# A change to a kernel

A Trainium2 kernel in raw Bass for eight cores. Each change is traced through the code before it is run; then its result is given, and at the end why.

## The inputs

From the reference program:

~~~python
D_MODEL = 1024
BATCH = 32
SEQ = 2048
DEPTH = 1
HEAD_DIM = 64
ROPE_THETA = 10000.0
BAND_BLOCK = 128
A_Q_HEADS = 8
A_KV_HEADS = 2
A_REP = A_Q_HEADS // A_KV_HEADS
A_WINDOW = 128
B_Q_HEADS = 8
B_KV_HEADS = 2
B_REP = B_Q_HEADS // B_KV_HEADS
CMP_BLOCK = 32
CMP_STRIDE = 16
CMP_HIDDEN = 256
SLC_BLOCK = 64
SLC_TOP_N = 16
B_WINDOW = 512
FFN_HIDDEN = ((-(-8 * D_MODEL // 3) + 255) // 256) * 256
ALPHA = (2 * DEPTH) ** 0.25
BETA = (8 * DEPTH) ** -0.25
LN_EPS = 1e-5
NEG = -1e30
BIG = 1e9
A_Q = A_Q_HEADS * HEAD_DIM
A_KV = A_KV_HEADS * HEAD_DIM
B_Q = B_Q_HEADS * HEAD_DIM
B_KV = B_KV_HEADS * HEAD_DIM
N_NSA_GATES = 3 * B_Q_HEADS
SPLIT_SIZES = (A_Q, A_KV, A_KV, B_Q, B_KV, B_KV, B_KV, B_KV, B_KV, B_KV, N_NSA_GATES, 2 * D_MODEL)
D_IN = A_Q + 2 * A_KV + B_Q + 6 * B_KV + N_NSA_GATES + 2 * D_MODEL
kernel_name = "hybrid_swa_sink_nsa_gated_deepnorm"
def setup_inputs(seed: int = 0) -> dict:
    key = jax.random.key(seed)
    ks = jax.random.split(key, 24)
    L = DEPTH
    def nrm(k, shape, scale):
        return jax.random.normal(k, shape, jnp.float32) * scale
    fan_c = CMP_BLOCK * HEAD_DIM
    return {
        "x": nrm(ks[0], (BATCH, SEQ, D_MODEL), 1.0),
        "w_in": nrm(ks[1], (L, D_MODEL, D_IN), D_MODEL ** -0.5),
        "sinks": nrm(ks[2], (L, A_Q_HEADS), 0.5),
        "cmp_pe_k": nrm(ks[3], (L, CMP_BLOCK, HEAD_DIM), 0.1),
        "cmp_w1_k": nrm(ks[4], (L, fan_c, CMP_HIDDEN), fan_c ** -0.5),
        "cmp_b1_k": nrm(ks[5], (L, CMP_HIDDEN), 0.01),
        "cmp_w2_k": nrm(ks[6], (L, CMP_HIDDEN, HEAD_DIM), CMP_HIDDEN ** -0.5),
        "cmp_pe_v": nrm(ks[7], (L, CMP_BLOCK, HEAD_DIM), 0.1),
        "cmp_w1_v": nrm(ks[8], (L, fan_c, CMP_HIDDEN), fan_c ** -0.5),
        "cmp_b1_v": nrm(ks[9], (L, CMP_HIDDEN), 0.01),
        "cmp_w2_v": nrm(ks[10], (L, CMP_HIDDEN, HEAD_DIM), CMP_HIDDEN ** -0.5),
        "w_proj_a": nrm(ks[11], (L, A_Q, D_MODEL), A_Q ** -0.5),
        "w_proj_b": nrm(ks[12], (L, B_Q, D_MODEL), B_Q ** -0.5),
        "w_out": nrm(ks[13], (L, D_MODEL, D_MODEL), BETA * D_MODEL ** -0.5),
        "ln1_g": 1.0 + nrm(ks[14], (L, D_MODEL), 0.01),
        "ln1_b": nrm(ks[15], (L, D_MODEL), 0.01),
        "w_gate": nrm(ks[16], (L, D_MODEL, FFN_HIDDEN), D_MODEL ** -0.5),
        "w_up": nrm(ks[17], (L, D_MODEL, FFN_HIDDEN), D_MODEL ** -0.5),
        "w_down": nrm(ks[18], (L, FFN_HIDDEN, D_MODEL), BETA * FFN_HIDDEN ** -0.5),
        "ln2_g": 1.0 + nrm(ks[19], (L, D_MODEL), 0.01),
        "ln2_b": nrm(ks[20], (L, D_MODEL), 0.01),
    }
~~~

## The kernel

This version passes the check below. Parts that the changes do not touch are left out, as marked.

~~~python
import numpy as np
from contextlib import ExitStack
import concourse.bass as bass
import concourse.mybir as mybir
from concourse.bass_utils import run_bass_kernel_spmd
F32 = mybir.dt.float32
BF16 = mybir.dt.bfloat16
AF = mybir.ActivationFunctionType
ALU = mybir.AluOpType
D = 1024
S = 2048
NT = 16
# ... lines 13 to 52 left out
    for qt in range(16):
# ... lines 54 to 63 left out
    tt = (np.arange(8, NT)[None, :, None] * 128 + np.arange(128)[:, None, None])
# ... lines 65 to 117 left out
    for kv in ("k", "v"):
# ... lines 119 to 130 left out
W_KC, W_VC, W_K1, W_KW, W_QA, W_QB, W_GM, W_P, W_G, W_U = 0, 1, 2, 4, 5, 9, 13, 29, 37, 59
# ... lines 132 to 164 left out
M_PT = 163520
# ... lines 166 to 169 left out
M_OT = 178176
# ... lines 171 to 175 left out
        self.handle = handle
# ... lines 177 to 179 left out
    def mark(self, *key, by=1):
        self.n += by
        self.marks[key] = self.n
        return by
    def at(self, *key):
        if self.known is None:
            return 0
        return self.known[key]
class Engine:
# ... lines 189 to 191 left out
    def wait_ge(self, sem, value):
        if value > self.passed.get(id(sem), 0):
            self.q.wait_ge(sem.handle, value)
            self.passed[id(sem)] = value
def bf(ap):
    return ap.bitcast(BF16)
def block_units(c, g):
    q0 = 4 * c
    units = [("c", g, q0, 0)]
    for qt in range(q0, q0 + 4):
        units += [("a", g, qt, kt) for kt in (qt - 1, qt) if kt >= 0]
    for qt in range(q0, q0 + 4):
# ... lines 204 to 206 left out
        own = [kt for kt in range(lo, qt) if kt != qt - 4]
        units += [("w", g, qt, kt) for kt in own]
        if qt >= 4:
            units.append(("w", g, qt, qt - 4))
        units.append(("w", g, qt, qt))
        units += [("s", g, qt, kt) for kt in range(qt + 1)]
    return units
class Plan:
    RINGS = {"z": 2, "t": 3, "o": 4, "row": 3, "hb": 2}
    def __init__(self):
        self.pe = []
        self.table = {"act": [], "dve": [], "pool": [], "sp": []}
        self.bank = {}
        self.before = {}
# ... lines 221 to 226 stand in the diff
        self.t_user = []
        self.row_user = []
        self.rset, self.set_of, self.o_of, self.z_of = [], {}, {}, {}
        self.done = {}
# ... lines 231 to 236 left out
        self.solo = True
        self.ptr = 0
# ... lines 239 to 241 left out
        self.y_ready = 0.0
# ... lines 243 to 249 left out
    def push(self, eng, t, *step):
        self.table[eng].append((t, 0, step))
        if eng == "act":
            self.act_t += 0.65
    def take(self, ring, ready):
        i = self.count[ring]
        self.count[ring] += 1
        return i, max(ready, self.rel.get((ring, i - self.RINGS[ring]), 0.0))
    def claim(self, item, b):
        self.bank[item] = b
        if self.user[b] is None:
            self.first[b] = item
            self.before.setdefault(item, [])
# ... lines 263 to 280 stand in the diff
        self.w_first.append(block not in self.w_seen)
        self.w_seen.setdefault(block, j)
        self.w_last.append(items[-1])
        for it in items:
            self.w_of.setdefault(it, []).append(j)
    def kv(self, kv, tc):
        it = ("kv", kv, tc)
        e = self.dense(it, 1.75)
# ... lines 289 to 292 left out
    def half(self, n, h, st):
        tj, st = self.take("t", st)
        self.t_user.append(("ro", n, h))
        self.push("dve", st, "rope", n, h, tj)
        d = st + (1.45 if self.rset[n][0] != "kw" else 1.6)
# ... lines 298 to 306 left out
    def rope_set(self, kind, k, tc):
        n = len(self.rset)
# ... lines 309 to 317 stand in the diff
                zi, sz = self.take("z", ends[h] + 0.2)
                self.z_of[n, h] = zi
                self.push("act", sz, "zq", n, h, zi)
                self.push("sp", sz + 0.85, "qd", n, h, zi)
                self.rel["z", zi] = sz + 3.6
                st = max(st, sz + 0.75)
        d = self.half(n, 0, st)
        self.free(a, d)
        if kind != "kw":
# ... lines 327 to 338 stand in the diff
        self.push("dve", e + 0.1, "cb", kv, hc)
        st = max(e + 0.4, self.rel.get(("gel", hc), 0.0))
        self.push("act", st, "gx", kv, hc)
        self.free(it, st + 0.5)
        self.push("dve", st + 0.5, "gel", kv, hc)
        self.push("act", st + 1.7, "gs", kv, hc)
        self.push("dve", st + 2.3, "h1", kv, hc)
        self.rel["gel", hc] = st + 2.8
    def comp_out(self):
        e = self.dense(("kcmp",), 0.4, self.rel["gel", 1])
        self.push("act", e + 0.2, "kcmp")
        self.free(("kcmp",), e + 4.2)
        for g in range(2):
            e = self.dense(("cva", g), 0.3)
            self.push("dve", e + 0.2, "cva", g)
            self.free(("cva", g), e + 0.6)
    def merge(self, c, fc):
        for x in sorted(self.later):
            if x[1][0] == "otr" and x[1][3] // 4 <= c:
                self.later.remove(x)
                self.transpose(*x)
        self.use(W_GM + fc, [("g", c, fc, 0)])
        self.use(W_P + fc, [("p", c, fc, 0), ("p", c, fc, 1)])
        self.use(W_GM + 8 + fc, [("g", c, fc, 1)])
        tj, ready = self.take("t", 0.0)
# ... lines 364 to 377 stand in the diff
    def row(self, what, tt, t):
        ri, rs = self.take("row", max(0.0, t - 12.0))
        self.row_user.append((what, tt))
# ... lines 381 to 389 left out
    def c2(self, tt):
# ... lines 391 to 400 stand in the diff
        self.push("sp", t, "hst", tt, ri)
# ... lines 402 to 407 stand in the diff
        self.rel["hb", self.h_slot[tt]] = e
# ... lines 409 to 414 stand in the diff
        for tc in range(2):
            g, u = ("gu", p, hc, tc, 0), ("gu", p, hc, tc, 1)
            e = self.dense(g, 1.75, self.hT_at if hc == 0 else 0.0)
# ... lines 418 to 420 left out
            e = self.dense(u, 1.75)
# ... lines 422 to 426 left out
    def down(self, tt):
        ri, ready = self.row("hrow", tt, self.t)
        for ch in range(2):
            it = ("dn", tt, ch)
            e = self.dense(it, 4.8, self.act_ready - 4.0)
# ... lines 432 to 434 left out
        t = self.norm(2, tt, ri, sd + 0.9)
# ... lines 436 to 453 stand in the diff
        for u in self.pairs[i]:
            kind, g, qt, kt = u
            if kind == "s" and qt >= 8 or kind == "w" and (kt == qt or kt == qt - 4) and qt >= 8:
                if ("aug", g, qt) not in self.done:
                    self.emit_until(("aug", g, qt))
                after = max(after, self.aug_ready[g, qt])
            dur += 0.3 if kt == qt or kind == "a" else 0.23
        it = ("S", i)
        a = 2 * (i % 2)
# ... lines 463 to 469 stand in the diff
            if kind == "c":
# ... lines 471 to 474 left out
            elif kt == qt and kind in "as":
                self.stage_free["b" if kind == "s" else "a", qt % 2] = t0 + dur + 0.1
                if kind == "a" and qt % 4 < 2:
                    self.push("dve", t0 + dur + 0.2, "stA", g, qt + 2)
        self.t = t0 + dur
        self.done[it] = self.t
        st = max(self.t + 0.15, self.act_t)
        self.table["act"].append((st, 0, ("exp", i)))
        self.act_t = st + 1.05
        self.exp_end[i] = st + 1.05
        self.drained[a] = self.drained[a + 1] = st + 1.05
    def value_product(self, i):
# ... lines 487 to 489 left out
        for u in self.pairs[i]:
            kind, g, qt, kt = u
# ... lines 492 to 494 left out
            if kt == k0:
                self.run += 1
# ... lines 497 to 503 stand in the diff
            kind, g, qt, kt = u
            if kind != "c" and kt != qt:
# ... lines 506 to 508 left out
            if kind == "a":
                self.push("dve", t, "da", g, qt)
                self.drained[b] = t + 1.2
                self.later.append((t + 1.4, ("otr", "a", g, qt)))
            elif kind == "c":
                self.push("dve", t, "dc", g, qt)
                self.drained[b] = t + (1.5 if qt < 8 else 2.6)
                if qt >= 8:
                    self.later.append((t + 5.0, ("aug", g, qt)))
            else:
                self.push("dve", t, "db", g, qt, kind)
                self.drained[b] = t + 1.2
# ... lines 521 to 529 left out
        while item not in self.done:
# ... lines 531 to 541 left out
    def make(self):
# ... lines 543 to 545 left out
        self.solo, self.ptr = False, 0
        n0 = 0
        for c in range(4):
            for g in range(2):
# ... lines 550 to 565 stand in the diff
        n = len(self.pairs)
        self.value_product(n - 2)
        self.value_product(n - 1)
        while self.later:
            x = min(self.later)
# ... lines 571 to 627 stand in the diff
        T = self.T = self.t
        for b in range(8):
            self.before[self.first[b]].append((-1, self.user[b]))
        n = len(self.w_block)
        for j in range(n):
            t = self.done[self.w_last[j - 6]] - (T if j < 6 else 0.0)
            self.table["sp"].append((t + 0.1, 0, ("w", j)))
            self.table["pool"].append((t + 0.1, 0, ("w", j)))
            if self.w_first[j]:
                self.table["sp"].append((t + 6.0, 0, ("ws", j)))
        for c in range(4):
            t = self.done["gu", c // 2, NHC - 1, 1, 1] - T + 0.2 + 0.1 * c
            self.table["pool"].append((t, 0, ("xT", c)))
        ends = {}
        for n, (kind, k, tc) in enumerate(self.rset):
# ... lines 643 to 648 left out
        for n, (kind, k, tc) in enumerate(self.rset):
# ... lines 650 to 663 left out
        t = self.done["c2", 15, 1]
# ... lines 665 to 667 left out
        for eng, rows in self.table.items():
            out = []
            for i, (t, d, step) in enumerate(rows):
# ... lines 671 to 674 left out
                out.append((t, i, d, step))
            self.table[eng] = [(d, step) for t, i, d, step in sorted(out, key=lambda r: r[:2])]
    @staticmethod
# ... lines 678 to 684 stand in the diff
        "a_const", "a_z", "a_kc", "a_v", "a_gx", "a_gs", "a_kcmp", "a_exp", "a_tg", "a_hbf", "a_hT", "a_silu",
# ... lines 686 to 707 left out
        self.plan = Plan()
# ... lines 709 to 712 left out
    def at(self, name, off, shape, dt):
        return self.nc.alloc_sbuf_tensor_at(name, list(shape), dt, offset=self.base + off)
# ... lines 715 to 746 left out
    def place(self):
        at = self.at
# ... lines 749 to 759 left out
        self.tt = [at("t%d" % i, M_T + 4096 * i, [128, 2, 512], F32) for i in range(3)]
# ... lines 761 to 763 left out
        self.Ksl = at("Ksl", M_KS, [128, 2, S], BF16)
        self.Kwa = at("Kwa", M_KW, [128, 2, S], BF16)
        self.V = at("V", M_V, [128, 6, NT, 65], BF16)
        self.gates = at("gates", M_G, [128, NT, 24], F32)
# ... lines 768 to 774 stand in the diff
        self.acc = [at("acc%d" % i, M_ACC + 1024 * i, [128, 256], F32) for i in range(2)]
# ... lines 776 to 782 stand in the diff
        self.w1 = [at("w1k", M_WOUT, [128, 16, 256], BF16), at("w1v", M_WOUT + 8192, [128, 16, 256], BF16)]
# ... lines 784 to 786 left out
        for sq in range(-1, self.nseq + 1):
# ... lines 788 to 790 left out
    def back(self, sq, i, n, ring):
        q, r = divmod(sq * n + i - ring, n)
        return (q, r) if q >= 0 else None
    def slot(self, sq, i, n, ring):
        return (sq * n + i) % ring
# ... lines 796 to 809 left out
    def pe_bank_free(self, pe, sq, item):
        s = self.sems
        for d, it in self.plan.before[item]:
            q = sq + d
            if q < 0:
                continue
            k = it[0]
            if k == "kv":
                pe.wait_ge(s["a_kc"], s["a_kc"].at(q, it[1], it[2]))
            elif k == "r":
                pe.wait_ge(s["v_t"], s["v_t"].at(q, it[1], 0 if self.plan.rset[it[1]][0] == "kw" else 1))
            elif k == "v":
                pe.wait_ge(s["a_v"], s["a_v"].at(q, it[1]))
            elif k == "c1":
                pe.wait_ge(s["a_gx"], s["a_gx"].at(q, it[1], it[2]))
            elif k == "kcmp":
                pe.wait_ge(s["a_kcmp"], s["a_kcmp"].at(q))
            elif k == "cva":
                pe.wait_ge(s["v_cva"], s["v_cva"].at(q, it[1]))
            elif k == "g":
                pe.wait_ge(s["a_tg"], s["a_tg"].at(q, it[1], it[2], it[3]))
            elif k == "p":
                pe.wait_ge(s["v_tm"], s["v_tm"].at(q, it[1], it[2], it[3]))
            elif k == "c2":
                pe.wait_ge(s["v_pre"], s["v_pre"].at(q, 1, it[1], it[2]))
            elif k == "dn":
                pe.wait_ge(s["v_pre"], s["v_pre"].at(q, 2, it[1], it[2]))
            elif k == "htr":
                pe.wait_ge(s["a_hT"], s["a_hT"].at(q, it[1]))
            elif k in ("otr", "aug"):
                pe.wait_ge(s["v_tr"], s["v_tr"].at(q, it))
            elif k == "S":
                pe.wait_ge(s["a_exp"], s["a_exp"].at(q, it[1]))
            elif k == "gu" and it[4] == 0:
                pe.wait_ge(s["a_silu"], s["a_silu"].at(q, it[1], it[2], it[3]))
            elif k == "gu":
                pe.wait_ge(s["v_act"], s["v_act"].at(q, it[1], it[2], it[3]))
            elif it[1] == "a":
                pe.wait_ge(s["v_otok"], s["v_otok"].at(q, it[2], it[3]))
            elif it[1] == "c":
                pe.wait_ge(s["v_acc"], s["v_acc"].at(q, it[2], it[3]))
            else:
                pe.wait_ge(s["v_tmp"], s["v_tmp"].at(q, it[1], it[2], it[3]))
# ... lines 853 to 883 left out
    def wait_block_free(self, eng, sq, j):
# ... lines 885 to 888 left out
        eng.wait_ge(s["p_dense"], s["p_dense"].at(b[0], self.plan.w_last[b[1]]))
# ... lines 890 to 892 left out
    def pool_input(self, pool, sq, c):
# ... lines 894 to 897 left out
        if sq > 0:
            pool.wait_ge(s["p_dense"], s["p_dense"].at(sq - 1, ("gu", c // 2, NHC - 1, 1, 1)))
# ... lines 900 to 905 left out
    def pool_step(self, pool, sq, step):
# ... lines 907 to 917 left out
        elif k == "wv":
            if sq == 0:
                g.dma_start(out=self.wv[:], in_=dr["wv"]).then_inc(s["d_cast_wv"].handle, s["d_cast_wv"].mark(sq, by=16))
        elif k == "eblk":
            if sq > 0:
                pool.wait_ge(s["p_dense"], s["p_dense"].at(sq - 1, self.last_down(sq - 1)))
            for i in range(2):
                g.dma_start(out=self.Ksl[64:96, i, :], in_=dr["eblk"]).then_inc(s["d_eblk"].handle, s["d_eblk"].mark(sq, by=16))
        elif k == "wout":
            if sq == 0:
                pool.wait_ge(s["p_dense"], s["p_dense"].at(sq, ("c1", 1, 1)))
# ... lines 929 to 941 left out
        elif k == "y":
# ... lines 943 to 945 left out
            if c > 0:
                pool.wait_ge(s["p_dense"], s["p_dense"].at(sq, ("c2", 4 * c - 1, 1)))
# ... lines 948 to 965 left out
    def wait_down_region(self, eng, sq):
        s = self.sems
        eng.wait_ge(s["p_dense"], s["p_dense"].at(sq, ("c2", NT - 1, 1)))
# ... lines 969 to 994 left out
    def pool_branch(self, pool, sq, gr, qt, kind):
# ... lines 996 to 1005 left out
        if b is not None:
            pool.wait_ge(s["p_dense"], s["p_dense"].at(b[0], ("otr", "b", b[1], b[2])))
# ... lines 1008 to 1027 left out
    def sp_step(self, sp, sq, step):
# ... lines 1029 to 1050 left out
        elif k == "w1":
            kv = step[1]
            if sq > 0:
                sp.wait_ge(s["p_dense"], s["p_dense"].at(sq - 1, self.last_down(sq - 1)))
# ... lines 1055 to 1057 left out
        elif k == "wv":
            if sq > 0:
                sp.wait_ge(s["p_dense"], s["p_dense"].at(sq - 1, self.last_down(sq - 1)))
                sp.wait_ge(s["d_store"], s["d_store"].at("wv"))
                q.dma_start(out=self.wv[:], in_=dr["wv_b"]).then_inc(s["d_wv"].handle, s["d_wv"].mark(sq, by=16))
        elif k == "wsv":
            if sq == 0:
# ... lines 1065 to 1069 left out
                q.dma_start(out=dr["wv_b"], in_=self.wv[:]).then_inc(s["d_store"].handle, s["d_store"].mark("wv", by=16))
                s["d_store"].marks[("w1",)] = s["d_store"].n
        elif k == "wout":
            if sq > 0:
                sp.wait_ge(s["p_dense"], s["p_dense"].at(sq, ("c1", 1, 1)))
# ... lines 1075 to 1093 left out
        elif k == "lnw":
            ln = step[1]
            if ln == 2:
                sp.wait_ge(s["v_row"], s["v_row"].at(sq, 1, NT - 1))
            elif sq > 0:
                sp.wait_ge(s["v_row"], s["v_row"].at(sq - 1, 2, NT - 1))
# ... lines 1100 to 1106 left out
        elif k in ("xrow", "hrow"):
# ... lines 1108 to 1132 left out
    def sp_rope_table(self, sp, sq, u):
# ... lines 1134 to 1136 left out
        elif sq > 0:
            sp.wait_ge(s["v_t"], s["v_t"].at(sq - 1, *self.plan.rope_last[6 - u]))
# ... lines 1139 to 1145 stand in the diff
        q, c = (sq, tc - 1) if tc > 0 else (sq - 1, 3)
        if q >= 0:
            last = max(i for u, i in self.plan.pair_of.items() if u[0] in kind and u[1] == gr and u[2] // 4 == c)
            sp.wait_ge(s["p_score"], s["p_score"].at(q, last))
    def sp_plain_queries(self, sp, sq, n, h, zi):
        s, q = self.sems, self.nc.sync
        kind, k, tc = self.plan.rset[n]
# ... lines 1153 to 1159 left out
    def sp_rotated(self, sp, sq, n, h, oi):
        s, q = self.sems, self.nc.sync
        kind, k, tc = self.plan.rset[n]
# ... lines 1163 to 1170 left out
        elif kind == "kw":
            for hf in range(2):
                for g in range(2):
                    q.dma_start(out=self.Kwa[32 * hf:32 * hf + 32, g, ts_], in_=o[64 * hf + 32 * g:64 * hf + 32 * g + 32, :]
# ... lines 1175 to 1184 left out
                    d.handle, d.mark(sq, oi, by=16))
        s["d_o%d" % (oi % 4)].marks[(sq, "set", n, h)] = d.n
# ... lines 1187 to 1204 stand in the diff
            i = self.slot(sq, j, self.n_w, 6)
            d = s["d_wc%d" % i] if sq == 0 and self.plan.w_first[j] else s["d_wr%d" % i]
            pe.wait_ge(d, d.at(sq, j))
            w.append(self.wr[i])
        if k in ("kv", "r", "g", "gu"):
            tc = it[2] if k == "kv" else it[1] if k == "g" else 2 * it[1] + it[3] if k == "gu" else self.plan.rset[it[1]][2]
            if k == "gu":
# ... lines 1212 to 1225 stand in the diff
        elif k == "kcmp":
            pe.wait_ge(s["v_h1"], s["v_h1"].at(sq, 1, 1))
# ... lines 1228 to 1241 left out
        elif k == "c2":
            tt, hf = it[1:]
# ... lines 1244 to 1250 stand in the diff
            tt = it[1]
            tb = bf(bank)
# ... lines 1253 to 1266 left out
        else:
# ... lines 1268 to 1271 left out
            else:
                pe.wait_ge(s["g_ot"], s["g_ot"].at(sq, g, qt))
# ... lines 1274 to 1280 stand in the diff
    def pe_compress(self, pe, sq, kv, hc, bank):
        s, t = self.sems, self.nc.tensor
# ... lines 1283 to 1290 left out
        for m in range(16):
            i = t.matmul(bank[:, 0:254], self.w1[kv][:, m, hc * 128:(hc + 1) * 128],
                         self.kc2[kv][:, :, m % 8, m // 8:m // 8 + 127], start=m == 0, stop=m == 15)
        return i
    def pe_wait_keys(self, eng, sq, kind, kt):
# ... lines 1296 to 1300 left out
    def pe_scores(self, pe, sq, i_):
        s, t = self.sems, self.nc.tensor
        self.pe_bank_free(pe, sq, ("S", i_))
        for j, (kind, g, qt, kt) in enumerate(self.plan.pairs[i_]):
            sb = self.bank[2 * (i_ % 2) + j]
            sh = sb.rearrange("p (h c) -> p h c", c=128)
            q0 = qt % 4 * 128
            k = {"a": g, "c": 2 + g, "s": 2 + g, "w": 2 + g}[kind]
            n = self.plan.set_of["q", k, qt // 4]
            if kind == "c":
                for h in range(2):
                    d = s["d_z%d" % (self.plan.z_of[n, h] % 2)]
                    pe.wait_ge(d, d.at(sq, "q", n, h))
                pe.wait_ge(s["a_kcmp"], s["a_kcmp"].at(sq))
                i = t.matmul(sb, self.kcmpV[:, g, qt, :], self.Qn[g][:, :, q0:q0 + 128], start=True, stop=True)
                continue
            for h in range(2):
                d = s["d_o%d" % (self.plan.o_of[n, h] % 4)]
                pe.wait_ge(d, d.at(sq, "set", n, h))
            if kind == "a":
                pe.wait_ge(s["v_stage"], s["v_stage"].at(sq, "A", g, qt))
                for h in range(2):
                    a, b = q0 + 64 * h, 64 * h
                    i = t.matmul(sh[:, :, b:b + 64], self.stA[qt % 2][:, 2 * (kt == qt) + h, :], self.QA[g][:, :, a:a + 64],
                                 start=True, stop=True)
            elif kt == qt or kind == "w" and kt == qt - 4:
                pe.wait_ge(s["v_stage"], s["v_stage"].at(sq, "B", g, qt))
                if qt >= 8:
                    pe.wait_ge(s["v_tr"], s["v_tr"].at(sq, ("aug", g, qt)))
                p0 = 0 if kind == "s" else 4 if kt == qt else 8
                for h in range(4):
                    a, b = q0 + 32 * h, 32 * h
                    i = t.matmul(sh[:, :, b:b + 32], self.stB[qt % 2][:, p0 + h, :], self.QB[g][:, :, a:a + 32],
                                 start=True, stop=True)
            else:
                self.pe_wait_keys(pe, sq, kind, kt)
                ks = slice(kt * 128, (kt + 1) * 128)
                if kind == "w":
                    i = t.matmul(sb, self.Kwa[0:64, g, ks], self.QB[g][0:64, :, q0:q0 + 128], start=True, stop=True)
                elif qt < 8:
                    i = t.matmul(sb, self.Ksl[0:64, g, ks], self.QB[g][0:64, :, q0:q0 + 128], start=True, stop=True)
                else:
                    pe.wait_ge(s["v_tr"], s["v_tr"].at(sq, ("aug", g, qt)))
                    pe.wait_ge(s["d_eblk"], s["d_eblk"].at(sq))
                    i = t.matmul(sb, self.Ksl[0:96, g, ks], self.QB[g][0:96, :, q0:q0 + 128], start=True, stop=True)
        i.then_inc(s["p_score"].handle, s["p_score"].mark(sq, i_))
    def pe_values(self, pe, sq, i_):
# ... lines 1348 to 1354 stand in the diff
        n = len(self.plan.pairs[i_])
# ... lines 1356 to 1361 stand in the diff
            pv = self.bank[self.plan.bank[run]]
            w = 97 if kind == "c" and qt >= 8 else 65
            for h in range(4):
                v = self.cva[g][:, 0:w] if kind == "c" else self.V[:, {"a": 0, "s": 2, "w": 4}[kind] + g, kt, :]
                i = t.matmul(pv[:, h * w:(h + 1) * w], pt[:, j * 512 + h * 128:j * 512 + (h + 1) * 128], v,
                             start=kt == first and h == 0, stop=last and h == 3, skip_group_check=True)
            if last:
                i.then_inc(s["p_pv"].handle, s["p_pv"].mark(sq, "run", kind, g, qt))
            elif j == n - 1:
                i.then_inc(s["p_pv"].handle, s["p_pv"].mark(sq, "pair"))
        s["p_pv"].marks[(sq, i_)] = s["p_pv"].n
# ... lines 1373 to 1378 left out
    def act_step(self, act, sq, step):
# ... lines 1380 to 1392 left out
        elif k == "zq":
# ... lines 1394 to 1397 left out
            act.wait_ge(s["p_dense"], s["p_dense"].at(sq, it))
# ... lines 1399 to 1402 left out
        elif k == "v":
            tt = step[1]
            bk = self.bank[self.plan.bank["v", tt]]
            act.wait_ge(s["p_dense"], s["p_dense"].at(sq, ("v", tt)))
# ... lines 1407 to 1409 left out
        elif k == "gx":
            kv, hc = step[1:]
            act.wait_ge(s["p_dense"], s["p_dense"].at(sq, ("c1", kv, hc)))
# ... lines 1413 to 1424 left out
        elif k == "kcmp":
            bk = self.bank[self.plan.bank["kcmp",]]
            act.wait_ge(s["p_dense"], s["p_dense"].at(sq, ("kcmp",)))
# ... lines 1428 to 1432 left out
        elif k == "tg":
            c, fc, i, tj = step[1:]
            act.wait_ge(s["p_dense"], s["p_dense"].at(sq, ("g", c, fc, i)))
# ... lines 1436 to 1438 left out
        elif k == "hbf":
# ... lines 1440 to 1442 left out
            if b is not None:
                act.wait_ge(s["p_dense"], s["p_dense"].at(b[0], ("htr", b[1])))
            a.copy(out=self.hbf[tt % 2][:], in_=self.rows[self.slot(sq, ri, 32, 3)][:]).then_inc(
                s["a_hbf"].handle, s["a_hbf"].mark(sq, tt))
        elif k == "hT":
            tt = step[1]
            act.wait_ge(s["p_dense"], s["p_dense"].at(sq, ("htr", tt)))
            a.copy(out=self.xT[:, :, tt * 128:(tt + 1) * 128],
                   in_=bf(self.bank[self.plan.bank["htr", tt]]).rearrange("p (a b) -> p a b", b=128)).then_inc(
                s["a_hT"].handle, s["a_hT"].mark(sq, tt))
        else:
            p, hc, tc, tj = step[1:]
            act.wait_ge(s["p_dense"], s["p_dense"].at(sq, ("gu", p, hc, tc, 0)))
# ... lines 1456 to 1458 left out
    def act_compression_input(self, act, sq, kv, tc):
        s, a = self.sems, self.nc.scalar
        act.wait_ge(s["p_dense"], s["p_dense"].at(sq, ("kv", kv, tc)))
# ... lines 1462 to 1480 left out
    def dve_run(self, dve, sq, step):
        s, v = self.sems, self.nc.vector
        k = step[0]
        if k == "start":
            if sq > 0:
                dve.wait_ge(s["p_dense"], s["p_dense"].at(sq - 1, self.last_down(sq - 1)))
# ... lines 1487 to 1491 left out
        elif k == "cb":
            if sq == 0:
                kv, hc = step[1:]
                j = 2 * kv + hc
                dve.wait_ge(s["p_dense"], s["p_dense"].at(sq, ("c1", kv, hc)))
# ... lines 1497 to 1513 left out
        elif k == "cva":
            g = step[1]
            dve.wait_ge(s["p_dense"], s["p_dense"].at(sq, ("cva", g)))
            v.tensor_scalar(out=self.cva[g][0:127, 0:64], in0=self.bank[self.plan.bank["cva", g]][0:127, 0:64], scalar1=0.5,
                            scalar2=None, op0=ALU.mult).then_inc(s["v_cva"].handle, s["v_cva"].mark(sq, g))
        elif k in ("stA", "stB"):
# ... lines 1520 to 1528 left out
        elif k == "tm":
# ... lines 1530 to 1532 left out
            dve.wait_ge(s["p_dense"], s["p_dense"].at(sq, ("p", c, fc, i)))
            v.scalar_tensor_tensor(out=t, in0=t, scalar=1.0, in1=self.bank[self.plan.bank["p", c, fc, i]], op0=ALU.add,
                                   op1=ALU.mult).then_inc(s["v_tm"].handle, s["v_tm"].mark(sq, c, fc, i))
        elif k in ("pre", "pre2"):
            tt, hf, ri = step[1:]
# ... lines 1538 to 1541 left out
            dve.wait_ge(s["p_dense"], s["p_dense"].at(sq, (what, tt, hf)))
            v.scalar_tensor_tensor(out=x, in0=x, scalar=al, in1=self.bank[self.plan.bank[what, tt, hf]], op0=ALU.mult,
                                   op1=ALU.add).then_inc(s["v_pre"].handle, s["v_pre"].mark(sq, ln, tt, hf))
        elif k == "ln":
# ... lines 1546 to 1548 left out
            for hf in range(2):
                v.bn_stats(out=st[:, 6 * hf:6 * hf + 6], in_=x[:, hf * 512:(hf + 1) * 512]).then_inc(
# ... lines 1551 to 1565 left out
        else:
            p, hc, tc, tj = step[1:]
            if (p, hc, tc) == (0, 0, 0):
                dve.wait_ge(s["g_ot"], s["g_ot"].at(sq, 1, NT - 1))
            dve.wait_ge(s["a_silu"], s["a_silu"].at(sq, p, hc, tc))
            dve.wait_ge(s["p_dense"], s["p_dense"].at(sq, ("gu", p, hc, tc, 1)))
# ... lines 1572 to 1574 left out
    def dve_rope(self, dve, sq, n, h, tj):
        s, v = self.sems, self.nc.vector
        kind, k, tc = self.plan.rset[n]
# ... lines 1578 to 1583 left out
        dve.wait_ge(s["p_dense"], s["p_dense"].at(sq, ("r", n, 0 if kind == "kw" else 1)))
# ... lines 1585 to 1596 left out
    def dve_stage(self, dve, sq, k, g, qt):
# ... lines 1598 to 1600 left out
        if k == "stA":
# ... lines 1602 to 1604 left out
            for j, kt in ((0, qt - 1), (2, qt)):
                if kt < 0:
                    continue
                self.pe_wait_keys(dve, sq, "a", kt)
# ... lines 1609 to 1615 left out
        for kind, j, kt, src in (("s", 0, qt, self.Ksl), ("w", 4, qt, self.Kwa), ("w", 8, qt - 4, self.Kwa)):
            if kt < 0:
                continue
            self.pe_wait_keys(dve, sq, kind, kt)
# ... lines 1620 to 1622 left out
    def dve_mixer_a(self, dve, sq, g, qt):
# ... lines 1624 to 1633 left out
        if b is not None:
            dve.wait_ge(s["p_dense"], s["p_dense"].at(b[0], ("otr", "a", b[1], b[2])))
# ... lines 1636 to 1638 left out
    def dve_compressed(self, dve, sq, g, qt):
        s, v = self.sems, self.nc.vector
        sm = self.small
# ... lines 1642 to 1647 stand in the diff
        v.reciprocal(out=sm[:, 12:16], in_=sm[:, 8:12]).then_inc(s["v_step"].handle, s["v_step"].mark())
# ... lines 1649 to 1670 left out
        v.match_replace(out=work, in_to_replace=sm[:, 40:48], in_values=imp, imm_value=-3e9).then_inc(
# ... lines 1672 to 1676 left out
        if b[2] >= 8:
            dve.wait_ge(s["p_dense"], s["p_dense"].at(b[0], ("aug", b[1], b[2])))
        elif sq > 0:
            dve.wait_ge(s["p_dense"], s["p_dense"].at(sq - 1, ("aug", 1, NT - 1)))
# ... lines 1681 to 1701 left out
    def dve_lay_out(self, dve, sq, it):
        s, v = self.sems, self.nc.vector
        tb = bf(self.bank[self.plan.bank[it]])
        dve.wait_ge(s["p_dense"], s["p_dense"].at(sq, it))
# ... lines 1706 to 1739 left out
~~~

## The check

Each version is built for the chip and then run in the instruction-level simulator with its race detector on. The run must end, and the outputs must be finite and agree with the reference within bounds. A version can fail by a data race, a semaphore race, a deadlock, NaN or inf, wrong values, a read of memory that it has not written, or a refusal by the build. The simulator fills memory that was never written with NaN and refuses most reads of bytes that still belong to an earlier tile.

## Change 1, to the kernel above

~~~diff
--- before.py
+++ after.py
@@ -221,6 +221,7 @@
         self.user = [None] * 8
         self.first = [None] * 8
         self.drained = [0.0] * 8
+        self.clear = [0.0] * 8
         self.t = 0.0
         self.count = {r: 0 for r in self.RINGS}
         self.rel = {}
@@ -263,18 +264,34 @@
         else:
             self.before.setdefault(item, []).append((0, self.user[b]))
         self.user[b] = item
+    def pick(self):
+        if not self.solo:
+            return 6 if self.drained[6] <= self.drained[7] else 7
+        self.ptr += 1
+        return (self.ptr - 1) % 8
     def dense(self, item, dur, after=0.0):
-        ring = range(8) if self.solo else (6, 7)
-        b = ring[self.ptr % len(ring)]
-        self.ptr += 1
+        b = self.pick()
         self.claim(item, b)
         start = max(self.t, self.drained[b], after)
-        self.pe.append(item)
+        self.pe.append((item, 0, 1))
         self.t = start + dur
+        self.done[item] = self.t
+        return self.t
+    def halves(self, item, dur, after=0.0):
+        b = self.pick()
+        self.claim(item, b)
+        self.drained[b] = 1e9
+        self.t = max(self.t, self.clear[b], after)
+        for i in range(2):
+            self.pe.append((item, i, 2))
+            self.t += dur / 2
+            if i == 0:
+                yield
         self.done[item] = self.t
         return self.t
     def free(self, item, t):
         self.drained[self.bank[item]] = t
+        self.clear[self.bank[item]] = t
     def use(self, block, items):
         j = len(self.w_block)
         self.w_block.append(block)
@@ -309,9 +326,10 @@
         self.rset.append((kind, k, tc))
         self.set_of[kind, k, tc] = n
         a, b = ("r", n, 0), ("r", n, 1)
-        ends = [self.dense(a, 1.75)]
+        ends = [(yield from self.halves(a, 1.75))]
         if kind != "kw":
-            ends.append(self.dense(b, 1.75))
+            yield
+            ends.append((yield from self.halves(b, 1.75)))
         st = ends[-1] + 0.2
         if kind == "q" and k >= 2:
             for h in range(2):
@@ -327,12 +345,14 @@
             d = self.half(n, 1, d)
             self.free(a, d)
             self.free(b, d)
+        yield
         return n
     def value(self, tt):
         it = ("v", tt)
-        e = self.dense(it, 1.45)
+        e = yield from self.halves(it, 1.45)
         self.push("act", e + 0.2, "v", tt)
         self.free(it, e + 1.2)
+        yield
     def comp(self, kv, hc):
         it = ("c1", kv, hc)
         e = self.dense(it, 1.9, self.kc_ready)
@@ -364,14 +384,16 @@
         self.t_user.append(("y", c, fc))
         for i in range(2):
             g, p = ("g", c, fc, i), ("p", c, fc, i)
-            e = self.dense(g, 1.75)
+            e = yield from self.halves(g, 1.75)
             st = max(e + 0.2, ready)
             self.push("act", st, "tg", c, fc, i, tj)
             self.free(g, st + 0.7)
+            yield
             e2 = self.dense(p, 0.9, self.ot_ready.get(c, 0.0))
             sd = max(e2 + 0.2, st + 0.8)
             self.push("dve", sd, "tm", c, fc, i, tj)
             self.free(p, sd + 0.8)
+            yield
         self.push("pool", sd + 0.9, "y", c, fc, tj)
         self.rel["t", tj] = sd + 2.4
         self.y_ready = sd + 2.4
@@ -391,10 +413,12 @@
         ri, ready = self.row("xrow", tt, self.t)
         for hf in range(2):
             it = ("c2", tt, hf)
-            e = self.dense(it, 1.75, max(self.y_ready, 0.0))
+            e = yield from self.halves(it, 1.75, max(self.y_ready, 0.0))
             sd = max(e + 0.2, ready)
             self.push("dve", sd, "pre", tt, hf, ri)
             self.free(it, sd + 0.8)
+            if hf == 0:
+                yield
         t = self.norm(1, tt, ri, sd + 0.9)
         hi, st = self.take("hb", t)
         self.push("act", st, "hbf", tt, ri, hi)
@@ -402,6 +426,7 @@
         self.rel["row", ri] = max(t + 3.0, st + 1.2)
         self.h_at[tt] = st + 1.2
         self.h_slot[tt] = hi
+        yield
     def htr(self, tt):
         it = ("htr", tt)
         e = self.dense(it, 0.7, self.h_at[tt])
@@ -409,6 +434,7 @@
         self.push("act", e + 0.2, "hT", tt)
         self.free(it, e + 1.3)
         self.hT_at = e + 1.4
+        yield
     def channel(self, p, hc):
         tj, ready = self.take("t", 0.0)
         self.t_user.append(("act", p, hc))
@@ -436,18 +462,24 @@
         self.push("sp", t, "out", tt, ri)
         self.rel["row", ri] = t + 3.0
     def attend(self, i0, i1, fill):
+        total = sum(n for n, f in fill)
+        pieces = (None for n, f in fill for x in f())
         k = 0
         for i in range(i0, i1):
             self.score(i)
             self.value_product(i - 2)
             self.late()
-            while k < len(fill) and k * (i1 - i0) < len(fill) * (i - i0 + 1):
-                fill[k]()
+            while k < total and k * (i1 - i0) < total * (i - i0 + 1):
+                next(pieces, None)
                 k += 1
                 self.late()
-        while k < len(fill):
-            fill[k]()
-            k += 1
+        for x in pieces:
+            pass
+    @staticmethod
+    def run_all(fill):
+        for n, f in fill:
+            for x in f():
+                pass
     def score(self, i):
         after = 0.0
         dur = 0.0
@@ -463,7 +495,7 @@
         for b in (a, a + 1):
             self.claim(it, b)
             after = max(after, self.drained[b])
-        self.pe.append(it)
+        self.pe.append((it, 0, 1))
         t0 = max(self.t, after)
         for u in self.pairs[i]:
             kind, g, qt, kt = u
@@ -497,7 +529,7 @@
                 r = ("run", kind, g, qt)
                 self.claim(r, 4 + self.run % 2)
                 start = max(start, self.drained[4 + self.run % 2])
-        self.pe.append(("P", i))
+        self.pe.append((("P", i), 0, 1))
         self.t = start + 0.13 * len(self.pairs[i])
         self.done["P", i] = self.t
         for u in self.pairs[i]:
@@ -550,16 +582,20 @@
                 n1 = n0 + len(block_units(c, g))
                 fill = []
                 if g == 0:
+                    fill += self.queries(c, 1)
+                    if c == 0:
+                        fill += self.keys(1) + [(2, lambda tt=tt: self.value(tt)) for tt in range(4, 8)] + self.keys(2)
                     if c >= 1:
-                        fill += self.queries(c, 1)
                         if c >= 2:
-                            fill += [lambda tt=4 * c - 6: self.htr(tt), lambda tt=4 * c - 5: self.htr(tt)]
-                        fill += [lambda c=c, f=f: self.merge(c - 1, f) for f in range(6)]
+                            fill += [(1, lambda tt=4 * c - 6: self.htr(tt)), (1, lambda tt=4 * c - 5: self.htr(tt))]
+                        fill += [(6, lambda c=c, f=f: self.merge(c - 1, f)) for f in range(6)]
                 else:
+                    if c == 0:
+                        fill += self.keys(3) + [(2, lambda tt=tt: self.value(tt)) for tt in range(8, 16)]
                     if c < 3:
                         fill += self.queries(c + 1, 0)
                     if c >= 1:
-                        fill += [lambda c=c, f=f: self.merge(c - 1, f) for f in range(6, 8)]
+                        fill += [(6, lambda c=c, f=f: self.merge(c - 1, f)) for f in range(6, 8)]
                         fill += self.outs(c - 1)
                 self.attend((n0 + 1) // 2, (n1 + 1) // 2 if (c, g) != (3, 1) else len(self.pairs), fill)
                 n0 = n1
@@ -571,57 +607,53 @@
             self.later.remove(x)
             self.transpose(*x)
         self.solo, self.ptr = True, 0
-        self.htr(10)
-        self.htr(11)
-        for f in range(8):
-            self.merge(3, f)
-        for x in self.outs(3):
-            x()
+        self.run_all([(1, lambda: self.htr(10)), (1, lambda: self.htr(11))])
+        self.run_all([(6, lambda f=f: self.merge(3, f)) for f in range(8)])
+        self.run_all(self.outs(3))
         self.push("sp", self.t, "wd")
         self.channel_mixer()
         self.finish_tables()
     def queries(self, c, g):
         def go(k):
-            n = self.rope_set("q", k, c)
+            n = len(self.rset)
             for h in range(2):
                 self.use((W_QA, W_QB)[k // 2] + 2 * (k % 2) + h, [("r", n, h)])
-        return [lambda: go(2 + g), lambda: go(g)]
+            return self.rope_set("q", k, c)
+        return [(4, lambda: go(2 + g)), (4, lambda: go(g))]
+    def keys(self, tc):
+        def go(kind):
+            n = len(self.rset)
+            if kind == "kw":
+                self.use(W_KW, [("r", n, 0)])
+            else:
+                for h in range(2):
+                    self.use(W_K1 + h, [("r", n, h)])
+            return self.rope_set(kind, 0, tc)
+        return [(4, lambda: go("k1")), (2, lambda: go("kw"))]
     def outs(self, c):
         t = 4 * c
-        return [lambda: self.c2(t), lambda: self.c2(t + 1), lambda: self.c2(t + 2), lambda: self.htr(t),
-                lambda: self.c2(t + 3), lambda: self.htr(t + 1)]
+        return [(4, lambda: self.c2(t)), (4, lambda: self.c2(t + 1)), (4, lambda: self.c2(t + 2)), (1, lambda: self.htr(t)),
+                (4, lambda: self.c2(t + 3)), (1, lambda: self.htr(t + 1))]
     def prologue(self):
         for kv in range(2):
             self.use((W_KC, W_VC)[kv], [("kv", kv, tc) for tc in range(4)])
             for tc in range(4):
                 self.kv(kv, tc)
-        for h in range(2):
-            self.use(W_K1 + h, [("r", 2 * i, h) for i in range(4)])
-        self.use(W_KW, [("r", 2 * i + 1, 0) for i in range(4)])
-        for x, tc in enumerate((1, 2, 3, 0)):
-            self.rope_set("k1", 0, tc)
-            self.rope_set("kw", 0, tc)
-            if x in (1, 2):
-                self.comp(x - 1, 0)
-                self.comp(x - 1, 1)
-        for tt in range(8):
-            self.value(tt)
+        self.run_all(self.keys(0))
+        for kv in range(2):
+            for hc in range(2):
+                self.comp(kv, hc)
+        self.run_all(self.queries(0, 0))
+        self.run_all([(2, lambda tt=tt: self.value(tt)) for tt in range(4)])
         self.comp_out()
-        for tt in range(8, NT):
-            self.value(tt)
-        for g in range(2):
-            for x in self.queries(0, g):
-                x()
     def channel_mixer(self):
         for p in range(2):
             for hc in range(NHC):
                 for i in range(2):
                     self.use((W_G, W_U)[i] + hc, [("gu", p, hc, tc, i) for tc in range(2)])
                 self.channel(p, hc)
-                if p == 0 and hc == 4:
-                    self.htr(14)
-                if p == 0 and hc == 6:
-                    self.htr(15)
+                if p == 0 and hc in (4, 6):
+                    self.run_all([(1, lambda: self.htr(12 + hc // 2))])
             for tt in range(8 * p, 8 * p + 8):
                 self.down(tt)
     def finish_tables(self):
@@ -678,7 +710,7 @@
     def rope_use(kind, tc):
         if kind == "q" and tc >= 1:
             return 3 + tc
-        return (3, 0, 1, 2)[tc]
+        return tc
 class Program:
     SEMS = [
         "p_dense", "p_score", "p_pv",
@@ -768,7 +800,7 @@
         self.pt = [at("pt%d" % i, M_PT + 2048 * i, [128, 1024], BF16) for i in range(3)]
         self.otA = [at("otA%d" % i, M_OTOK + 512 * i, [128, 256], BF16) for i in range(3)]
         self.otB = [at("otB%d" % i, M_OTOK + 1536 + 512 * i, [128, 256], BF16) for i in range(2)]
-        self.wv = at("wv", M_PT, [128, 8, 408], BF16)
+        self.wv = at("wv", M_OT + 8192, [128, 8, 408], BF16)
         self.small = at("small", M_SM, [128, 64], F32)
         self.imp = at("imp", M_SM + 256, [128, 64], F32)
         self.selb = at("selb", M_SM + 512, [128, 96], BF16)
@@ -776,7 +808,7 @@
         self.tmpo = [at("tmpo%d" % i, M_ACC + 2048 + 1024 * i, [128, 256], F32) for i in range(2)]
         self.h1T = at("h1T", M_ACC, [128, 2, 2, 254], BF16)
         self.OT = [at("OT%d" % i, M_OT + 8192 * i, [128, 8, 512], BF16) for i in range(2)]
-        self.kc2 = [at("kc2", M_OT, [128, 2, 8, 128], BF16), at("vc2", M_OT + 8192, [128, 2, 8, 128], BF16)]
+        self.kc2 = [at("kc2", M_OT, [128, 2, 8, 128], BF16), at("vc2", M_OT + 4096, [128, 2, 8, 128], BF16)]
         self.yT = at("yT", M_YT, [128, 8, 512], BF16)
         self.gel = [at("gel%d" % i, M_YT + 4064 * i, [128, 4, 254], F32) for i in range(2)]
         self.Wout = at("Wout", M_WOUT, [128, 8, D], BF16)
@@ -1139,7 +1171,7 @@
             if u == 1:
                 sp.wait_ge(s["p_dense"], s["p_dense"].at(sq - 1, self.last_down(sq - 1)))
         d = s["d_rope%d" % (u % 2)]
-        tc = (1, 2, 3, 0, 1, 2, 3)[u]
+        tc = (0, 1, 2, 3, 1, 2, 3)[u]
         self.nc.sync.dma_start(out=self.rope[u % 2][:], in_=self.dr["rope"][tc]).then_inc(d.handle, d.mark(sq, u, by=16))
     def wait_queries_read(self, sp, sq, kind, gr, tc):
         s = self.sems
@@ -1187,18 +1219,19 @@
     def pe_program(self):
         pe = Engine(self.nc.tensor)
         for sq in range(self.nseq):
-            for item in self.plan.pe:
-                self.pe_item(pe, sq, item)
-    def pe_item(self, pe, sq, it):
+            for item, part, parts in self.plan.pe:
+                if item[0] == "S":
+                    self.pe_scores(pe, sq, item[1])
+                elif item[0] == "P":
+                    self.pe_values(pe, sq, item[1])
+                else:
+                    self.pe_item(pe, sq, item, part, parts)
+    def pe_item(self, pe, sq, it, part, parts):
         s, t = self.sems, self.nc.tensor
         k = it[0]
-        if k == "S":
-            self.pe_scores(pe, sq, it[1])
-            return
-        if k == "P":
-            self.pe_values(pe, sq, it[1])
-            return
-        self.pe_bank_free(pe, sq, it)
+        if part == 0:
+            self.pe_bank_free(pe, sq, it)
+        n0, n1 = 8 * part // parts, 8 * (part + 1) // parts
         bank = self.bank[self.plan.bank[it]]
         w = []
         for j in self.plan.w_of.get(it, []):
@@ -1212,14 +1245,14 @@
                 pe.wait_ge(s["a_hT"], s["a_hT"].at(sq, 4 * tc + 3))
             else:
                 pe.wait_ge(s["d_xT%d" % tc], s["d_xT%d" % tc].at(sq))
-            for c in range(8):
+            for c in range(n0, n1):
                 i = t.matmul(bank, w[0][:, c, :], self.xT[:, c, tc * 512:(tc + 1) * 512], start=c == 0, stop=c == 7)
         elif k == "v":
             tt = it[1]
             d = s["d_cast_wv" if sq == 0 else "d_wv"]
             pe.wait_ge(d, d.at(sq))
             pe.wait_ge(s["d_xT%d" % (tt // 4)], s["d_xT%d" % (tt // 4)].at(sq))
-            for c in range(8):
+            for c in range(n0, n1):
                 i = t.matmul(bank[:, 0:408], self.xT[:, c, tt * 128:(tt + 1) * 128], self.wv[:, c, :], start=c == 0, stop=c == 7)
         elif k == "c1":
             i = self.pe_compress(pe, sq, it[1], it[2], bank)
@@ -1244,7 +1277,7 @@
             pe.wait_ge(s["g_y"], s["g_y"].at(sq, tt // 4, 7))
             d = s["d_cast_wout" if sq == 0 else "d_wout"]
             pe.wait_ge(d, d.at(sq))
-            for c in range(8):
+            for c in range(n0, n1):
                 i = t.matmul(bank, self.yT[:, c, tt % 4 * 128:(tt % 4 + 1) * 128], self.Wout[:, c, hf * 512:(hf + 1) * 512],
                              start=c == 0, stop=c == 7)
         elif k == "htr":
@@ -1274,7 +1307,8 @@
                 ot = self.otB[qt % 2]
             for j in range(2):
                 i = t.transpose(bf(bank)[:, j * 128:(j + 1) * 128], ot[:, j * 128:(j + 1) * 128], self.ident[:])
-        i.then_inc(s["p_dense"].handle, s["p_dense"].mark(sq, it))
+        if part == parts - 1:
+            i.then_inc(s["p_dense"].handle, s["p_dense"].mark(sq, it))
     @staticmethod
     def a_slot(sq, g, qt):
         return (32 * sq + 8 * (qt // 4) + 4 * g + qt % 4) % 3
@@ -1348,7 +1382,6 @@
         s, t = self.sems, self.nc.tensor
         pe.wait_ge(s["a_exp"], s["a_exp"].at(sq, i_))
         if i_ == 0:
-            pe.wait_ge(s["a_v"], s["a_v"].at(sq, NT - 1))
             pe.wait_ge(s["v_start"], s["v_start"].at(sq))
             pe.wait_ge(s["v_cva"], s["v_cva"].at(sq, 1))
         pt = self.pt[self.slot(sq, i_, len(self.plan.pairs), 3)]
@@ -1356,6 +1389,8 @@
         for j, (kind, g, qt, kt) in enumerate(self.plan.pairs[i_]):
             first = {"a": max(0, qt - 1), "c": 0, "s": 0, "w": max(0, qt - 3)}[kind]
             last = kind == "c" or kt == qt
+            if kind != "c":
+                pe.wait_ge(s["a_v"], s["a_v"].at(sq, kt))
             run = ("run", kind, g, qt)
             if kt == first:
                 self.pe_bank_free(pe, sq, run)
@@ -1642,6 +1677,7 @@
         w = 97 if qt >= 8 else 65
         pvc = self.bank[self.plan.bank["run", "c", g, qt]][:, 0:4 * w].rearrange("p (h c) -> p h c", c=w)
         dve.wait_ge(s["p_pv"], s["p_pv"].at(sq, "run", "c", g, qt))
+        dve.wait_ge(s["a_v"], s["a_v"].at(sq, qt))
         v.tensor_scalar(out=sm[:, 8:12], in0=pvc[:, :, 64], scalar1=1e-30, scalar2=None, op0=ALU.max).then_inc(
             s["v_step"].handle, s["v_step"].mark())
         self.dve_step(dve)
~~~

### Trace

1. The diff, hunk by hunk.
- `Plan.__init__` adds `clear`, eight floats.
- `pick` replaces the round robin: outside `solo` it takes bank 6 or 7 by smaller `drained`, and in `solo` it rotates over eight.
- `dense` uses `pick` and appends `(item, 0, 1)`.
- `halves` is new: a generator that claims a bank, sets `drained[b] = 1e9` and emits two parts with a yield between.
- `free` also sets `clear`.
- `rope_set`, `value`, `merge`, `c2` and `htr` become generators.
- `attend` steps through `pieces` and calls `late()` after each; `run_all` drains a list.
- `score` and `value_product` append triples.
- The fills gain K sets and V tiles for tc 1 to 3. `queries`, `outs` and `prologue` are reshaped, and `keys` is new.
- `rope_use` and the `tc` tuple change the order of the rope tables.
- `wv` moves to `M_OT + 8192` and `vc2` to `M_OT + 4096`.
- `pe_program` and `pe_item` split chunks with `n0, n1`, and `p_dense` rises on the last part only.
- `pe_values` drops the wait for `a_v` NT-1 and waits for `a_v` kt; `dve_compressed` waits for `a_v` qt.

2. Memory moves. `kc2` holds 2*8*128*2 = 4096 bytes, so `kc2` ends at M_OT+4096, where `vc2` begins, and `vc2` ends at M_OT+8192. `wv` holds 8*408*2 = 6528 bytes, ending at M_OT+14720. `OT[1]` spans M_OT+8192 to M_OT+16384, so `wv` lies inside it. Can `OT[1]` be written while `wv` is still read? V tiles 8 to 15 are emitted in the fill of (c=0, g=1), and `x` pieces left over are drained at the end of that `attend`. If `OT[1]` is chunk 1's buffer, its layout follows `p_dense` of a later PE item. The Trainium skill states that matmuls start and complete in program order, so that count covers the V tiles. The wait of the `wv_b` store against that write sits in omitted lines; no finding rests on it.

3. Split accumulation. With parts=2, part 0 runs c=0..3 and part 1 runs c=4..7. `start=c == 0` and `stop=c == 7` keep one group. `i` is set in both parts, and the increment comes once. Between the parts other matmuls run into other banks; clearing `has_written` covers only the bank written, so the partial sum survives provided the bank is not handed out in between.

4. V readiness. `pe.wait_ge(s["a_v"], ... .at(sq, kt))` replaces the all-tiles wait. For chunk 0, qt reaches 3 and the prologue emits tiles 0 to 3. Tiles 4 to 7 come with (0,0) and 8 to 15 with (0,1), so each is emitted before chunk 1. The gates, formerly covered by the NT-1 wait, get the new DVE wait on `a_v` qt. These are consistent.

5. Rope tables. The set order is tc 0 keys, tc 0 queries, then 1, 2, 3, then queries of tc 1 with u=4. The tuple `(0, 1, 2, 3, 1, 2, 3)` gives u=4 table 1. Matches `rope_use`.

6. Is a bank always available to an item emitted during a yield? Outside `solo` the scores use 0 to 3 (`a = 2 * (i % 2)`), the runs use 4 and 5 (`4 + self.run % 2`), so everything else shares 6 and 7.
`value`, `merge` and `c2` call `free` right after the second part with no yield between, so each holds one bank at a time. A transpose emitted meanwhile sees 1e9 on that bank and takes the other.

7. `rope_set` for "q" or "k1" differs. Run: `halves(a)` takes, say, bank 6, sets 1e9 and emits part 0, then yields. Part 1 is emitted, then an explicit `yield`, with `a` not freed. Then `halves(b)` takes bank 7, sets 1e9, emits part 0 and yields. Now drained[6] = drained[7] = 1e9. Both are freed only after part 1 of `b`, by `self.free(a, d)` and `self.free(b, d)`.
In that window control is in `attend`, whose next line is `self.late()`, and perhaps `score`, `value_product` and `late` again. `value_product` appends `("otr", ...)` and `("aug", ...)` to `later`; `score` calls `emit_until(("aug", g, qt))`.

8. What would such an emission do? The body of `late` is omitted, but these transposes are p_dense items with entries in `plan.bank`, and only 6 and 7 remain for them, through `dense`. `pick` compares 1e9 <= 1e9 and returns 6. `claim` records `(0, ("r", n, 0))` (or the open `b`, if that sits on 6). `start` becomes 1e9.
On the PE, `pe_bank_free` for k == "r" waits `s["v_t"].at(q, n, 1)`. The DVE's rope half 1 is reached through `dve_rope`, which waits `p_dense` for `("r", n, 1)`. That increment belongs to part 1 of `b`, placed on the PE queue after the transpose. The PE waits for DVE, DVE waits for the PE: a cycle.

9. Does the window get hit? Chunk 0 with g=0: c gives about 4 units, a 7, w 10, s 10, so about 31 units or 15 pairs. The fill's total is 8+6+8+6 = 28 pieces, about two per pair. Windows with both banks held: two query sets and two k1 sets there; then one k1 and two query sets; then two each in later blocks that have queries. That is about 17 windows. Each block emits eight otr transposes, plus aug for qt >= 8; by the printed lines an `a` otr becomes due 1.4 and an aug 5.0 after its run. In chunk 1 with g=0, 44 pieces against 29 pairs makes a window roughly two thirds of a pair, with a due transpose about every third or fourth pair. Some hit among 17 windows is very likely, although no single one can be fixed without the omitted times.

10. Could a printed line prevent it? `clear` is used only in `halves` for its start time; nothing in `attend`, `dense` or `pick` tests for two held banks. Before the change `rope_set` ran without yielding, so the unchanged `late` had no need of such a test. `run_all` in `solo` rotates over eight banks, so the epilogue is not exposed.

11. Weighing. Layout, split groups, V waits and rope order hold as printed. The likely failure is a transpose emitted between the halves of the second rope product, on a bank whose release needs a later PE instruction. The cycle is independent of run-time timing once the plan contains it, so a deadlock is forecast; the doubt is the omitted `late` and the exact plan times.

Verdict before the run: it deadlocks (chance of passing: 23 in 100).

### Result

The version deadlocked.

~~~text
DeadlockException: Deadlock detected!
simulate(): machine quiescent with 5 timeline(s) still parked — deadlock:
  Core 0: PE waits for DVE, DVE waits for PE.
  Core 0: PE is stuck at I-7140 (EventSemaphore, just before kernel.py:1309): v_t (Sem121) is 9 and must be >= 11. DVE I-45032 (TensorTensor, kernel.py:1630) would add 1, but comes 7 instructions after I-45025, where DVE is stuck; 166 more instructions would add to it.
  Core 0: DVE is stuck at I-45025 (EventSemaphore, just before kernel.py:1749): p_dense (Sem100) is 30 and must be >= 31. PE I-7143 (Matmult, kernel.py:1309) would add 1, but comes 3 instructions after I-7140, where PE is stuck; 2125 more instructions would add to it.
  Core 0: SP is stuck at I-3031 (EventSemaphore, just before kernel.py:1072): p_dense (Sem100) is 30 and must be >= 33. PE I-7143 (Matmult, kernel.py:1309) would add 1, but comes 3 instructions after I-7140, where PE is stuck; 2125 more instructions would add to it.
  Core 0: ACT is stuck at I-39553 (EventSemaphore, just before kernel.py:1424): p_score (Sem101) is 5 and must be >= 6. PE I-7162 (Matmult, kernel.py:1349) would add 1, but comes 22 instructions after I-7140, where PE is stuck; 1006 more instructions would add to it.
  Core 0: PL is stuck at I-200 (EventSemaphore, just before kernel.py:1025): v_t (Sem121) is 9 and must be >= 10. DVE I-45032 (TensorTensor, kernel.py:1630) would add 1, but comes 7 instructions after I-45025, where DVE is stuck; 166 more instructions would add to it.
~~~

## Trying a fix

Steps 7 and 8 found it. PE wants `v_t` 11 (9 reached), the rope of set 5 (`queries(0, 1)`), before the transpose raising `p_dense` to 31; DVE awaits 31 before either rope half. The second product must therefore never be left open beside the first.

~~~diff
--- before.py
+++ after.py
@@ -330,5 +330,5 @@
         if kind != "kw":
             yield
-            ends.append((yield from self.halves(b, 1.75)))
+            ends.append(self.dense(b, 1.75))
         st = ends[-1] + 0.2
         if kind == "q" and k >= 2:
@@ -620,5 +620,5 @@
                 self.use((W_QA, W_QB)[k // 2] + 2 * (k % 2) + h, [("r", n, h)])
             return self.rope_set("q", k, c)
-        return [(4, lambda: go(2 + g)), (4, lambda: go(g))]
+        return [(3, lambda: go(2 + g)), (3, lambda: go(g))]
     def keys(self, tc):
         def go(kind):
@@ -630,5 +630,5 @@
                     self.use(W_K1 + h, [("r", n, h)])
             return self.rope_set(kind, 0, tc)
-        return [(4, lambda: go("k1")), (2, lambda: go("kw"))]
+        return [(3, lambda: go("k1")), (2, lambda: go("kw"))]
     def outs(self, c):
         t = 4 * c
~~~

After the yield that follows `a`, `dense(b)` takes the other bank and both ropes are planned and both banks freed before control returns. A transpose in any remaining gap finds one bank not held. Two-product sets now have three pieces, which the counts match. The remaining risk is what the deadlock hid: `wv` inside `OT[1]` with its store to `wv_b`, and left-out waits that assumed the old order of V tiles and keys. Chance of passing: 72 in 100.

The patched version passed the check.

The run confirms that the plan now completes and that the checked outputs hold, with the new `wv` placement kept; the patched version was not run on a chip. The patch cures the fault. It gives up the split of the second rope product, so no attention work is placed inside it. The yield between the two products and all other splits stay. The two piece counts were not tested alone. No other printed place holds two banks across a yield.

## Why change 1 failed

The deciding rule comes from the code: a bank's release must not need an instruction queued behind the wait for it. Before the change `rope_set` ran without a yield, so `attend` could call `late` only after both banks had been given to `free`. The mark `drained[b] = 1e9` only makes `pick` prefer the other bank, so it protects nothing once both carry it. A chip would hang too, since the semaphore waits themselves form the cycle.

The trace in hindsight. The trace's forecast was right. Steps 7 and 8 decided it: both banks held across a yield, then a transpose placed on one of them. Step 8 closed the cycle through `p_dense` of part 1 of `b`; the run shows DVE parked earlier, at the transpose's own count, so the same bank clash closes one link sooner. The result settles step 9's doubt, whether a window is hit. Steps 7 and 8 rested partly on the omitted body of `late`, and step 2 left the `wv_b` store against `OT[1]` open; the patched version keeps that placement and passed the check.

To carry over. When an emitter that allocates from two banks is split into pieces with yields, count at each yield the banks still held, and check that what the caller may emit there can get a bank whose release needs nothing queued later.
